# A change to a kernel

A Trainium2 kernel in Tile. Each change is traced through the code before it is run; then its result is given, and at the end why.

## The inputs

From the reference program:

~~~python
D_MODEL = 1024
BATCH = 1
SEQ = 512
DEPTH = 2
CHUNK = 64
HEAD_DIM = 64
N_MIX_HEADS = D_MODEL // HEAD_DIM
MEM_HEADS = 4
SELF_HEADS = N_MIX_HEADS - MEM_HEADS
SWA_KV_HEADS = 3
SWA_GROUP = SELF_HEADS // SWA_KV_HEADS
WINDOW = 128
WINDOW_CHUNKS = WINDOW // CHUNK
ROT_DIM = HEAD_DIM // 4
ROT_HALF = ROT_DIM // 2
ROPE_THETA = 500000.0
FOX_BLOCK = 128
MEM_LEN = 256
D_FF = ((8 * D_MODEL // 3 + 127) // 128) * 128
N_EXPERTS = 8
TOP_K = 2
EXPERT_BLOCK = 128
LN_EPS = 1e-5
NEG = -1e30
ATTN_SCALE = HEAD_DIM ** -0.5
DN_ALPHA = (2.0 * DEPTH) ** 0.25
DN_BETA = (8.0 * DEPTH) ** -0.25
N_SWA_LAYERS = (DEPTH + 1) // 2
N_FOX_LAYERS = DEPTH // 2
SWA_IN = (SELF_HEADS + 2 * SWA_KV_HEADS + MEM_HEADS) * HEAD_DIM
FOX_IN = (3 * SELF_HEADS + MEM_HEADS) * HEAD_DIM + SELF_HEADS
kernel_name = "hybrid_swa_fox_memxattn_deepnorm_moe"
_drawn_inputs = setup_inputs
def setup_inputs(seed: int = 0) -> dict:
    key = jax.random.key(seed)
    ks = jax.random.split(key, 20)
    nrm = jax.random.normal
    f32 = jnp.float32
    x = nrm(ks[0], (BATCH, SEQ, D_MODEL), f32)
    mem = nrm(ks[1], (BATCH, MEM_LEN, D_MODEL), f32)
    offset = jax.random.randint(ks[2], (BATCH, 1), 0, 1 << 16, dtype=jnp.int32)
    positions = offset + jnp.arange(SEQ, dtype=jnp.int32)[None, :]
    sd = D_MODEL ** -0.5
    sf = D_FF ** -0.5
    return {
        "x": x,
        "mem": mem,
        "positions": positions,
        "w_in_swa": nrm(ks[3], (N_SWA_LAYERS, D_MODEL, SWA_IN), f32) * sd,
        "attn_sinks": nrm(ks[4], (N_SWA_LAYERS, SELF_HEADS), f32) * 0.5,
        "w_in_fox": nrm(ks[5], (N_FOX_LAYERS, D_MODEL, FOX_IN), f32) * sd,
        "b_forget": jax.random.uniform(ks[6], (N_FOX_LAYERS, SELF_HEADS), f32, 1.0, 4.0),
        "w_mem_kv": nrm(ks[7], (DEPTH, D_MODEL, 2 * MEM_HEADS * HEAD_DIM), f32) * sd,
        "w_out": nrm(ks[8], (DEPTH, D_MODEL, D_MODEL), f32) * sd * DN_BETA,
        "ln_attn_g": 1.0 + 0.02 * nrm(ks[9], (DEPTH, D_MODEL), f32),
        "ln_attn_b": 0.02 * nrm(ks[10], (DEPTH, D_MODEL), f32),
        "w_ffn_in": nrm(ks[11], (N_SWA_LAYERS, D_MODEL, 2 * D_FF), f32) * sd,
        "w_ffn_out": nrm(ks[12], (N_SWA_LAYERS, D_FF, D_MODEL), f32) * sf * DN_BETA,
        "w_router": nrm(ks[13], (N_FOX_LAYERS, D_MODEL, N_EXPERTS), f32) * sd,
        "b_router": 0.01 * nrm(ks[14], (N_FOX_LAYERS, N_EXPERTS), f32),
        "w_exp_in": nrm(ks[15], (N_FOX_LAYERS, N_EXPERTS, D_MODEL, 2 * D_FF), f32) * sd,
        "w_exp_out": nrm(ks[16], (N_FOX_LAYERS, N_EXPERTS, D_FF, D_MODEL), f32) * sf * DN_BETA,
        "ln_ffn_g": 1.0 + 0.02 * nrm(ks[17], (DEPTH, D_MODEL), f32),
        "ln_ffn_b": 0.02 * nrm(ks[18], (DEPTH, D_MODEL), f32),
    }
def setup_inputs(seed=0):
    import zlib
    import numpy as np
    out = dict(_drawn_inputs(seed))
    spreads = {}
    factors = {'attn_sinks': 39.954, 'b_router': 3.446}
    for name, (base, spread) in spreads.items():
        noise = np.random.default_rng([zlib.crc32(name.encode()), seed]).standard_normal(out[name].shape)
        drawn = base * np.exp(spread * noise) if base else spread * noise
        out[name] = __import__('jax').numpy.asarray(drawn.astype(out[name].dtype))
    for name, factor in factors.items():
        out[name] = (out[name] * factor).astype(out[name].dtype)
    return out
~~~

## The kernel

This version passes the check below. Parts that the changes do not touch are left out, as marked.

~~~python
import math
from contextlib import ExitStack
import concourse.bass as bass
import concourse.tile as tile
from concourse import mybir
from concourse._compat import with_exitstack
FT = mybir.dt.float32
BF = mybir.dt.bfloat16
FH = mybir.dt.float16
I32 = mybir.dt.int32
AF = mybir.ActivationFunctionType
OP = mybir.AluOpType
AX = mybir.AxisListType
PSUM = bass.MemoryType.PSUM
D = 1024
S = 512
NT = S // 128
# ... lines 18 to 20 left out
HD = 64
NH = 12
MH = 4
ML = 256
NEXP = 8
ALPHA = 4.0 ** 0.25
EPS = 1e-5
NEG = -1e30
# ... lines 29 to 36 left out
SW = 256.0
SX = 4.0
SM = 16.0
SA = 16.0
SQ = 8.0
SV = 8.0
SP = 4096.0
SG = 32768.0
DS = 1.0 / (SX * SW)
# ... lines 46 to 52 left out
CMAX = max(CAP)
# ... lines 54 to 56 left out
KEEP = 1
PRE = 4
LDV = 2
NQK = 3
# ... lines 61 to 69 left out
class Weights:
    only = 0
    def __init__(self, nc, raw, hl):
        self.nc, self.raw, self.hl = nc, raw, hl
        self.first, self.chunks = [0], []
# ... lines 75 to 77 left out
        self.deep, self.more = None, 0
# ... lines 79 to 81 left out
        self.deep, self.more = pool, n
    def add(self, *parts):
        for src, n in parts:
# ... lines 85 to 88 left out
    def load(self):
        while self.dma < len(self.chunks):
# ... lines 91 to 102 left out
            src = c[0]() if callable(c[0]) else c[0]
# ... lines 104 to 108 left out
        self.only = self.dma + n
        self.load()
        self.only = 0
    def upper(self, force):
# ... lines 113 to 128 left out
        self.wait.append((t[:, p:e], h[:, p:e], l[:, p:e], e == c[1]))
# ... lines 130 to 133 left out
    def lower(self):
        src, h, l, end = self.wait.pop(0)
        self.nc.vector.scalar_tensor_tensor(l, src, SW, h, op0=OP.mult, op1=OP.subtract)
# ... lines 137 to 140 left out
        for _ in range(n):
# ... lines 142 to 152 left out
class View:
    def __init__(self, w, u, which, n, base=0):
        self.w, self.u, self.which, self.n, self.base = w, u, which, n, base
    def __getitem__(self, i):
# ... lines 157 to 164 left out
        lo, hi = c.start or 0, self.n if c.stop is None else c.stop
# ... lines 166 to 174 left out
def trunk_kernel(ctx, tc, x, mem, positions, w_in_swa, attn_sinks, w_in_fox, b_forget, w_mem_kv, w_out,
# ... lines 176 to 178 left out
    base = ctx.enter_context(tc.tile_pool(name="base", bufs=1))
# ... lines 180 to 187 left out
    def bank(name="A"):
        return ps.tile([128, 512], FT, name="bk", tag="A", bufs=4)
    def bank2():
        return ps.tile([128, 2, 512], FT, name="bk2", tag="S", bufs=2)
    def high(o, i, scale=1.0):
        nc.scalar.activation(o, i, AF.Copy, scale=scale)
    def low(o, i, scale, h):
        nc.vector.scalar_tensor_tensor(o, i, scale, h, op0=OP.mult, op1=OP.subtract)
# ... lines 196 to 199 left out
    def phase(name):
        st = ExitStack()
        return st, st.enter_context(tc.tile_pool(name=name, bufs=1, side="right", reuse_waits="tile"))
    W = Weights(nc, rawp, hlp)
# ... lines 204 to 234 left out
    def exp_src(e):
        if isinstance(e, int):
            wi, wo = w_exp_in[0, e], w_exp_out[0, e]
        else:
            wi, wo = [w[0][bass.ds(e, 1)].rearrange("o f c -> (o f) c") for w in (w_exp_in, w_exp_out)]
        return wsrc(wi), wsrc(wo)
    expert = {0: 0}
    def exp_of(s, which):
        if s not in expert:
            expert[s] = nc.sync.value_load(eid[0:1, s:s + 1], min_val=0, max_val=NEXP - 1)
        return exp_src(expert[s])[which]
    u_ei, u_eo = [], []
    W.from_ = len(W.chunks)
    def add_exp(s, which, *parts):
        return W.add(*((lambda s=s, k=k, c=c: exp_of(s, which)[:, k[0]:k[1], c[0]:c[1]],
                        (k[1] - k[0]) * (c[1] - c[0])) for k, c in parts))
    for s in range(NEXP):
        u_ei.append([add_exp(s, 0, *[((k, k + 4), (c, c + 512)) for k in (0, 4)])
                     for q in range(QUADS) for c in (512 * q, FF + 512 * q)])
        u_ei[s].append(add_exp(s, 0, *[((0, KD), (c + 512 * QUADS, c + 512 * QUADS + 256)) for c in (0, FF)]))
        if s < LAST:
            u_eo.append([add_exp(s, 1, *[((k, k + 2), (0, D)) for k in range(k0, min(k0 + 4, KF), 2)])
                         for k0 in range(0, KF, 4)])
        else:
            u_eo.append([add_exp(s, 1, ((k0, k1), (c, c + 512)), ((k1, k0 + kn), (c, c + 512)))
                         for c in (0, 512) for k0, kn in KG for k1 in (k0 + (kn + 1) // 2,)])
    eps = {}
    for sc in (1.0, SM * SW, SA * SW):
        eps[1.0 / sc] = base.tile([128, 1], FT, name=f"eps{len(eps)}")
        nc.gpsimd.memset(eps[1.0 / sc], EPS * sc * sc)
    jp = base.tile([128, 128], I32, name="jp")
    nc.gpsimd.iota(jp, pattern=[[1, 128]], base=0, channel_multiplier=-1)
    identf = base.tile([128, 128], FT, name="identf")
    nc.vector.tensor_scalar(identf, jp, 0.0, None, op0=OP.is_equal)
    identb = base.tile([128, 128], BF, name="identb")
    nc.vector.tensor_scalar(identb, jp, 0.0, None, op0=OP.is_equal)
    xtok = base.tile([128, NT, D], FT, name="xtok")
    xT = (xTp.tile([128, KD, S], FH, name="xTh"), xTp.tile([128, KD, S], FH, name="xTl"))
    memT = (memp.tile([128, KD, ML], FH, name="memTh"), memp.tile([128, KD, ML], FH, name="memTl"))
    xr = x[0].rearrange("(t p) d -> p t d", p=128)
    def grid(pool, name, pattern, n, cm=0, at=base):
        v = pool.tile([128, CMAX], I32, name="tmp_i")[:, :n]
        nc.gpsimd.iota(v, pattern=pattern, base=0, channel_multiplier=cm)
# ... lines 278 to 280 left out
    def router_consts(pool):
        R = {}
        R["iota_c"] = grid(pool, "iota_c", [[1, CMAX]], CMAX)
        R["iota8"] = grid(pool, "iota8", [[1, NEXP]], NEXP)
        tid = base.tile([128, NT, 2], FH, name="tid")
# ... lines 286 to 289 left out
        for name, op in (("below", OP.is_gt), ("upto8", OP.is_ge)):
            R[name] = base.tile([128, NEXP, NEXP], FT, name=name)
            nc.vector.tensor_scalar(R[name], diff, 0.0, None, op0=op)
        R["first"] = base.tile([128, NEXP], FT, name="first")
        nc.vector.tensor_scalar(R["first"], R["iota8"], -1.0, None, op0=OP.mult)
        nc.vector.memset(R["first"][:, 0:1], FAR * NEXP)
        R["room"] = base.tile([128, NEXP, NT], FT, name="room")
# ... lines 297 to 300 left out
        nc.vector.tensor_scalar(R["spare"], R["spare"], -float(S), None, op0=OP.add)
        R["full"] = base.tile([128, NEXP, NT], FT, name="full")
# ... lines 303 to 306 left out
        for name, v in (("crow", CAP), ("turn", TURN)):
            R[name] = base.tile([128, NEXP], FT, name=name)
            for s in range(NEXP):
                nc.vector.memset(R[name][:, s:s + 1], float(v[s]))
        R["before"] = base.tile([128, 128], BF, name="before")
        nc.vector.tensor_scalar(R["before"], jp, 0.0, None, op0=OP.is_gt)
        R["ones"] = base.tile([128, 128], BF, name="ones")
# ... lines 314 to 316 left out
        R["wr"] = [base.tile([128, KD, NEXP], FH, name=n) for n in ("wrh", "wrl")]
        nc.vector.tensor_scalar(R["wr"][0], wrt, SW, None, op0=OP.mult)
        low(R["wr"][1], wrt, SW, R["wr"][0])
        R["br"] = base.tile([128, NEXP], FT, name="br")
        nc.gpsimd.dma_start(R["br"], bass.AP(tensor=b_router.tensor, offset=b_router.offset,
                                             ap=[[0, 128], [1, NEXP]]))
        return R
    def transposed(src, dst, t, before=lambda q: None):
        for q in range(2):
            before(q)
            b = bank()
            bv = b.rearrange("p (k n) -> p k n", n=128)
            for k in range(4):
                nc.tensor.transpose(bv[:, k, :], src[:, (4 * q + k) * 128:(4 * q + k + 1) * 128], identf)
            o = (slice(None), slice(4 * q, 4 * q + 4), slice(t * 128, (t + 1) * 128))
            high(dst[0][o], bv, SX)
# ... lines 333 to 355 stand in the diff
            o = lnp.tile([128, D], FT, **(kw or {"name": name}))
            eng.dma_start(o, bass.AP(tensor=w.tensor, offset=w.offset, ap=[[0, 128], [1, D]]))
            t.append(o)
        return t
    def res_half(t, h, src, s, st):
        o = xtok[:, t, h * 512:(h + 1) * 512]
        nc.vector.scalar_tensor_tensor(o, o, ALPHA / s, src, op0=OP.mult, op1=OP.add)
        nc.vector.bn_stats(st[:, 6 * h:6 * h + 6], o)
    def res_quarter(t, q, src, s, st):
        o = xtok[:, t, q * 256:(q + 1) * 256]
        nc.vector.scalar_tensor_tensor(o, o, ALPHA / s, src, op0=OP.mult, op1=OP.add)
# ... lines 367 to 379 left out
    def centre(o, mean, gb, n, h):
        c = slice(h * 512, h * 512 + 512)
        nc.vector.scalar_tensor_tensor(o[:, c], o[:, c], mean, gb[0][:n, c], op0=OP.subtract, op1=OP.mult)
# ... lines 383 to 406 left out
            for h in range(2):
                stretch(o, w[:, 3], gb, n, h)
    def att_scores(it):
# ... lines 410 to 431 stand in the diff
        it["w"] = w
        nc.vector.tensor_reduce(w[:, 0], sv, axis=AX.X, op=OP.max)
        if it["sink"] is not None:
            nc.vector.scalar_tensor_tensor(w[:, 1], w[:, 0], CS, it["sink"], op0=OP.mult, op1=OP.max)
            nc.vector.tensor_scalar(w[:, 1], w[:, 1], -1.0, None, op0=OP.mult)
            nc.vector.tensor_add(w[:, 4], it["sink"], w[:, 1])
        else:
            nc.vector.tensor_scalar(w[:, 1], w[:, 0], -CS, None, op0=OP.mult)
    def att_exp(it):
        nh, nk, sv, w = it["nh"], it["nk"], it["S"], it["w"]
        p = it["pool"].tile([128, 1024], FT, name="P", bufs=3)
        it["P"] = p[:, :nh * nk].rearrange("p (h n) -> p h n", h=nh)
        for h in range(nh):
            nc.scalar.activation(it["P"][:, h, :], sv[:, h, :], AF.Exp, bias=w[:, 1, h:h + 1], scale=CS,
                                 accum_out=w[:, 2, h:h + 1])
        if it["sink"] is not None:
            nc.scalar.activation(w[:, 4], w[:, 4], AF.Exp)
    def att_norm(it):
        w = it["w"]
        den = w[:, 2]
        if it["sink"] is not None:
# ... lines 453 to 455 left out
        for h in range(it["nh"]):
            if h >= PN:
                nc.gpsimd.tensor_mul(it["P"][:, h, :], it["P"][:, h, :],
                                     w[:, 5, h:h + 1].to_broadcast([128, it["nk"]]))
            else:
                nc.vector.tensor_scalar(it["P"][:, h, :], it["P"][:, h, :], w[:, 5, h:h + 1], None, op0=OP.mult)
    def att_trans(it):
        nh, nkb = it["nh"], it["nk"] // 128
        h_ = it["pool"].tile([128, 8, 128], FH, name="PTh", bufs=2)
        l_ = it["pool"].tile([128, 8, 128], FH, name="PTl", bufs=2)
        it["PT"] = (h_, l_)
        lows = []
        for j0 in range(0, nh * nkb, 4):
            n = min(4, nh * nkb - j0)
            b = bank().rearrange("p (k n) -> p k n", n=128)
            for j in range(n):
                hh, kb = divmod(j0 + j, nkb)
                nc.tensor.transpose(b[:, j, :], it["P"][:, hh, kb * 128:(kb + 1) * 128], identf)
# ... lines 474 to 477 left out
    def att_out(it, mixT):
        nh, nkb = it["nh"], it["nk"] // 128
        h_, l_ = it["PT"]
        o = bank().rearrange("p (k n) -> p k n", n=128)
        for pr in range(nh // 2):
            for kb in range(nkb):
                for p in range(3):
                    for half in range(2):
                        hh = 2 * pr + half
                        vh, vl = it["v"](hh, kb)
                        nc.tensor.matmul(o[64 * half:64 * half + 64, pr, :], vl if p == 2 else vh,
                                         (l_ if p == 1 else h_)[:, it["order"].index(hh) * nkb + kb, :],
                                         start=kb == 0 and p == 0, stop=kb == nkb - 1 and p == 2)
        m = (slice(None), slice(it["blk"], it["blk"] + nh // 2), slice(it["b"] * 128, it["b"] * 128 + 128))
        sc = SM / (SP * SV)
        high(mixT[0][m], o[:, :nh // 2, :], sc)
        low(mixT[1][m], o[:, :nh // 2, :], sc, mixT[0][m])
    class Att:
        def __init__(self, mixT, order):
            self.order = order
            self.s = [None, None, None]
            self.m = mixT
        def step(self, it=None, fill=()):
# ... lines 501 to 508 left out
            todo = {"W": lambda: W.tick(2), "w": lambda: W.tick(1), "F": lambda: run(fill),
                    "L": lambda: run(lows)}
            if it:
                todo.update(S=lambda: att_scores(it), M=maxima)
            if a:
                todo["N"] = lambda: att_norm(a)
            if b:
                todo["T"] = lambda: lows.extend(att_trans(b))
            if c:
                todo["O"] = lambda: att_out(c, self.m)
            for stage in self.order:
                if stage in todo:
                    todo[stage]()
            self.s = [it, a, b]
# ... lines 523 to 531 stand in the diff
            wh, wl = unit(u, 512)
            b = bank()[:, :ML]
# ... lines 534 to 541 stand in the diff
            c = slice(m * 128, m * 128 + 128)
            for k in range(KD):
                mm3(b, memT[0][:, k, c], memT[1][:, k, c], wh[:, k, 256:], wl[:, k, 256:], k == 0, k == KD - 1)
            high(VM[0][:, m, :], b, DS * SV)
            low(VM[1][:, m, :], b, DS * SV, VM[0][:, m, :])
            if m == 1:
                W.free(u)
        return [lambda: kpair(0), lambda: kpair(1), lambda: vtile(0), lambda: vtile(1)]
    def qc_proj(wh, wl, c0, Qm):
        for p in range(MH // 2):
            b = bank()
# ... lines 553 to 559 stand in the diff
        s = 1.0 / (SM * SW)
        wh, wl = unit(us[h], 512)
        c = slice(t * 128, t * 128 + 128)
        halved = last and t == NT - 1
        if h == 0:
            sts[t] = small.tile([128, 24], FT, name="st24", bufs=1) if halved else small.tile([128, 12], FT, name="st")
        n = 256 if halved and h else 512
        b = [bank() for _ in range(512 // n)]
# ... lines 568 to 579 left out
        if h == 0:
            if t > LDV and us is u_o0:
# ... lines 582 to 590 left out
    def finish(us, mixT, gb, left, *f):
        for t, h in left:
            out_half(us, mixT, gb, t, h, *f)
    mix0, mp = phase("mix0")
# ... lines 595 to 601 stand in the diff
    mr = mem[0].rearrange("(t p) d -> p t d", p=128)
    for t in range(2):
        nc.sync.dma_start(memtok[t], mr[:, t, :])
    W.load_n(2)
    for t in range(NT):
        nc.sync.dma_start(xtok[:, t, :], xr[:, t, :])
    W.load()
# ... lines 609 to 615 stand in the diff
    nc.vector.memset(smask[64:128, 0:64], NEG)
    ang = sp.tile([128, NT, 8], FT, name="ang")
    sin = sp.tile([128, NT, 8], FT, name="sin")
    cos = sp.tile([128, NT, 8], FT, name="cos")
    n1 = sp.tile([128, NT, 8], FT, name="n1")
    posf = sp.tile([128, NT], FT, name="posf")
    def reduce_turns(parts):
        nc.vector.tensor_scalar(n1, ang, 1.0 / TWO_PI, None, op0=OP.mult)
        nc.vector.tensor_scalar(n1, n1, MAGIC, None, op0=OP.add)
        nc.vector.tensor_scalar(n1, n1, MAGIC, None, op0=OP.subtract)
        for c in parts:
# ... lines 627 to 635 stand in the diff
            b = bank().rearrange("p (k n) -> p k n", n=128)
            for k in range(4):
                nc.tensor.transpose(b[:, k, :], memtok[t][:, (4 * q + k) * 128:(4 * q + k + 1) * 128], identf)
            o = (slice(None), slice(4 * q, 4 * q + 4), slice(t * 128, (t + 1) * 128))
            high(memT[0][o], b, SX)
            low(memT[1][o], b, SX, memT[0][o])
    m0 = mem_kv(u_m0, memT, KM0, VM0)
    for i, f in enumerate(m0):
        f()
# ... lines 645 to 650 stand in the diff
    reduce_turns((C1, C2, C3))
    nc.vector.tensor_scalar(ang, ang, PI_F, -PI_F, op0=OP.min, op1=OP.max)
    nc.scalar.activation(sin, ang, AF.Sin)
# ... lines 654 to 656 left out
    def v_proj(t):
        wh, wl = unit(u_a, 448)
        b = bank()[:, :192]
# ... lines 660 to 662 left out
        high(V[0][:, t, :], b, DS * SV)
        low(V[1][:, t, :], b, DS * SV, V[0][:, t, :])
# ... lines 665 to 667 left out
    qc_proj(*unit(u_a, 448), 192, Qm)
    W.free(u_a)
    def rope_proj(u, c0, n, t):
        wh, wl = unit(u, 448 if u == u_k else 512)
        b = bank()[:, :n]
# ... lines 673 to 676 left out
        nh = n // HD
        twice = c0 >= 256 and u == u_k
        qk = sp.tile([128, 6, HD], FT, name="qk", bufs=2 + KEEP)
        bv = b.rearrange("p (h d) -> p h d", d=HD)
        if twice:
            nh *= 2
            nc.scalar.activation(qk.rearrange("p (h i) d -> p h i d", i=2),
                                 bv[:, :, None, :].to_broadcast([128, nh // 2, 2, HD]), AF.Copy, scale=DS * SQ)
        else:
            nc.scalar.activation(qk[:, :nh], bv, AF.Copy, scale=DS * SQ)
        r = sp.tile([128, 4, 6, 8], FT, name="rope", bufs=1)
        r1, r2 = qk[:, :nh, 0:8], qk[:, :nh, 8:16]
        cb = cos[:, t, None, :].to_broadcast([128, nh, 8])
        sb = sin[:, t, None, :].to_broadcast([128, nh, 8])
        nc.gpsimd.tensor_mul(r[:, 0, :nh], r1, cb)
        nc.gpsimd.tensor_mul(r[:, 1, :nh], r2, sb)
        nc.gpsimd.tensor_mul(r[:, 2, :nh], r2, cb)
        nc.gpsimd.tensor_mul(r[:, 3, :nh], r1, sb)
        nc.gpsimd.tensor_sub(r1, r[:, 0, :nh], r[:, 1, :nh])
        nc.gpsimd.tensor_add(r2, r[:, 2, :nh], r[:, 3, :nh])
        return qk
    def rope_evac(g, qk, t):
        c = slice(t * 128, t * 128 + 128)
        b = bank().rearrange("p (k n) -> p k n", n=128)
        if g is None:
            for k in range(3):
                nc.tensor.transpose(b[:, k, :], qk[:, 2 * k:2 * k + 2, :].rearrange("p i d -> p (i d)"), identf)
# ... lines 704 to 723 stand in the diff
    part = {"k": (u_k, 256, 192), "2": (u_k, 0, 256), "0": (u_q, 0, 256), "1": (u_q, 256, 256)}
    def swa_fill(which):
        g, t = which[0], int((which + "0")[1])
        if g == "o":
            flush()
            return out_half(u_o0, mixT, gb0, *out_left.pop(0), turn0)
# ... lines 730 to 736 stand in the diff
        if t == NT - 1 and g in (1, 2):
            W.free(u)
    def flush(keep=0):
# ... lines 740 to 742 left out
    def swa_all():
        yield from mem_items(Qm, KM0, VM0, sp, 6)
        yield from swa_items(2)
        for pair in zip(swa_items(0), swa_items(1)):
            yield from pair
        yield from (None,) * 3
# ... lines 749 to 751 left out
    gb0 = ln_load(sp, ln_attn_g[0], ln_attn_b[0])
    for it, p in zip(swa_all(), plan, strict=True):
        att.step(it, [lambda w=w: swa_fill(w) for w in p] or [flush])
    finish(u_o0, mixT, gb0, out_left, turn0)
    sw.close()
    mix0.close()
    zx, zp = phase("first")
    XA = [zp.tile([128, KD, CMAX], FH, name=f"xa{i}") for i in range(2)]
    cx, cp = phase("masks")
    cmask = cp.tile([128, 128], BF, name="cmask")
    nc.vector.tensor_scalar(cmask, jp, 0.0, NEG, op0=OP.is_gt, op1=OP.mult)
# ... lines 763 to 777 stand in the diff
        av = fp.tile([128, S], FT, name="av", bufs=2)
        nc.scalar.activation(sa, b[:, 0, :], AF.Silu, scale=DS)
        nc.vector.scalar_tensor_tensor(av, b[:, 1, :], DS * SA, sa, op0=OP.mult, op1=OP.mult)
        high(actT[0][:, j, :], av)
        low(actT[1][:, j, :], av, 1.0, actT[0][:, j, :])
        W.tick(1)
    for i, u in enumerate(u_fi):
        wh, wl = unit(u, 256)
        if i == 0:
            bb = [bank2(), bank2()]
            for t in range(NT):
# ... lines 789 to 791 left out
                for jj in range(2):
                    f = slice(jj * 128, jj * 128 + 128)
                    for s in range(2):
                        for k in range(KD):
                            mm3(bb[jj][:, s, c], wh[:, s, k, f], wl[:, s, k, f], xT[0][:, k, c], xT[1][:, k, c],
                                k == 0, k == KD - 1)
                W.tick(1)
            for jj in range(2):
                gate_evac(jj, bb[jj])
# ... lines 801 to 811 left out
    R = router_consts(fp)
    selectors()
    gb = ln_load(fp, ln_ffn_g[0], ln_ffn_b[0])
    total = nc.dram_tensor("expert_sums", (S + CMAX, D), FT).ap()
    zero = fp.tile([128, D], FT, name="zero")
    nc.gpsimd.memset(zero, 0.0)
    for r in range(0, S + CMAX, 128):
# ... lines 819 to 821 left out
    sts = [small.tile([128, 12], FT, name="st") for _ in range(NT)]
    for h in range(2):
        if h == 0:
            acc = [bank() for _ in range(NT)]
        else:
            b4 = [bank2() for _ in range(NT // 2)]
# ... lines 828 to 851 left out
    Vx = (mp.tile([128, NT, NH * HD], FH, name="Vxh"), mp.tile([128, NT, NH * HD], FH, name="Vxl"))
    KM1, VM1 = mem_tiles(mp)
    fl = mp.tile([128, NT, NH], FT, name="fl")
    bf = mp.tile([128, NH], FT, name="bf")
    mixT = (mp.tile([128, KD, S], FH, name="mixTh"), mp.tile([128, KD, S], FH, name="mixTl"))
    nc.gpsimd.dma_start(bf, bass.AP(tensor=b_forget.tensor, offset=b_forget.offset, ap=[[0, 128], [1, NH]]))
    m1 = mem_kv(u_m1, memT, KM1, VM1)
    for ch in BO:
        if ch == "m":
            m1.pop(0)()
        else:
# ... lines 863 to 869 stand in the diff
        b = bank()
        for lo, n, o in ((0, 256, 0), (512, NH, 256)):
            for k in range(KD):
                mm3(b[:, o:o + n], xT[0][:, k, c], xT[1][:, k, c], wh[:, k, lo:lo + n], wl[:, k, lo:lo + n],
                    k == 0, k == KD - 1)
        high(Vx[0][:, t, 512:], b[:, :256], DS * SV)
        low(Vx[1][:, t, 512:], b[:, :256], DS * SV, Vx[0][:, t, 512:])
        nc.vector.scalar_tensor_tensor(fl[:, t, :], b[:, 256:256 + NH], DS, bf, op0=OP.mult, op1=OP.add)
        W.tick(1)
    qc_proj(wh, wl, 256, Qm)
    W.free(u_xv2)
    fe = op.tile([128, NT, NH], FT, name="ch")
# ... lines 882 to 906 stand in the diff
        def f():
            wh, wl = unit(u_xv1, 512)
            c = slice(t * 128, t * 128 + 128)
            b = bank()
            for k in range(KD):
                mm3(b, xT[0][:, k, c], xT[1][:, k, c], wh[:, k, :], wl[:, k, :], k == 0, k == KD - 1)
            high(Vx[0][:, t, :512], b, DS * SV)
            low(Vx[1][:, t, :512], b, DS * SV, Vx[0][:, t, :512])
# ... lines 915 to 921 left out
    QK = {}
    done = []
    def qk_fill(p, which, t0=0, t1=S):
        def f():
            if p < 4:
                wh, wl = unit(u_xk if which else u_xq, 512)
                c = slice(p * 128, p * 128 + 128)
            else:
# ... lines 930 to 946 stand in the diff
                done.append(t1 - t0)
            if sum(done) == 2 * S:
# ... lines 949 to 963 stand in the diff
    x2d = nc.dram_tensor("x2_rows", (S, D), FT).ap()
    V3 = [128, NT, NEXP]
    V4 = [128, NT, NEXP, NEXP]
    V2 = [128, NEXP, NEXP]
    iota_c, iota8, tid, below, upto8 = [R[n] for n in ("iota_c", "iota8", "tid", "below", "upto8")]
    crow, room, full, spare, turn, first, before, ones, wr, br = [
        R[n] for n in ("crow", "room", "full", "spare", "turn", "first", "before", "ones", "wr", "br")]
# ... lines 971 to 976 left out
    lg, rank, posm = [base.tile(V3, FT, name=n) for n in ("lg", "rank", "posm")]
    selb = base.tile(V3, BF, name="selb")
    pT = {}
    def route(t, b=None):
        nc.scalar.dma_start(x2d[t * 128:(t + 1) * 128, :], xtok[:, t, :])
        b = (bank() if b is None else b)[:, :NEXP]
# ... lines 983 to 985 left out
        nc.vector.scalar_tensor_tensor(lg[:, t, :], b, DS, br, op0=OP.mult, op1=OP.add)
    def ranks(t0, t1, g4, e4):
# ... lines 988 to 990 left out
        cross(g4[:, c], lo_, hi_, OP.is_gt)
        cross(e4[:, c], lo_, hi_, OP.is_equal)
# ... lines 993 to 996 left out
        nc.vector.tensor_scalar(posm[:, c], rank[:, c], 1.0, FAR, op0=OP.is_gt, op1=OP.mult)
    def rows_of(i, t):
        return xT[i][:, 2 * t:2 * t + 2, :]
    def pair(t, h):
        c = slice(512 * h, 512 * h + 512)
        x = xtok[:, t, c]
        high(rows_of(0, t)[:, h, :], x)
        nc.gpsimd.tensor_sub(rows_of(1, t)[:, h, :], x, rows_of(0, t)[:, h, :])
    def turn1(t):
        pT[t] = op.tile([128, 2, KD, 128], FH, name="P", bufs=3)
        transposed(xtok[:, t, :], (pT[t][:, 0], pT[t][:, 1]), 0, lambda q: pair(t, q))
    def rank_tmp():
        tmp = op.tile([128, 1024], FT, name="P", bufs=3).rearrange("p (i t a b) -> p i t a b", i=4, t=NT, b=NEXP)
# ... lines 1010 to 1023 left out
    def choose(js, ts):
        for j in js:
            i, k = divmod(j, KD)
            for t in ts:
                v = rows_of(i, t)[:, k // 4, k % 4 * 128:k % 4 * 128 + 128]
                o = xe_out[i][:, k // 4, k % 4 * CM:k % 4 * CM + CM]
                nc.tensor.matmul(o, v, oh_[0][:, t, :CM], start=k % 4 == 0 and t == 0, stop=t == NT - 1,
                                 skip_group_check=True)
                if C0 > CM:
                    o = xe_out[2][:, j * (C0 - CM):(j + 1) * (C0 - CM)]
                    nc.tensor.matmul(o, v, oh_[0][:, t, CM:C0], start=j == 0 and t == 0, stop=t == NT - 1,
                                     skip_group_check=True)
# ... lines 1036 to 1046 left out
    def aside(t, h, k):
# ... lines 1048 to 1057 left out
        if (t, h, k) == (3, 1, 11):
            oh_.append(op.tile([128, NT, CMAX], FH, name="PTh", bufs=2))
# ... lines 1060 to 1071 left out
        for ch in n:
# ... lines 1073 to 1085 left out
    order = [(p, h, w) for p in range(4) for h in range(2) for w in (1, 0)]
    order += [(p, h, w) for h in range(2) for p in (4, 5) for w in (1, 0)]
    for it, n in zip(fox_all(), FOXC.split(), strict=True):
# ... lines 1089 to 1120 left out
    def fetch(pool, oh, n, rows_too=True):
        b = bank()
        idx = pool.tile([128, 2], I32, name="idx", bufs=2)
        to = pool.tile([128, 2], I32, name="to", bufs=2)
        rows = []
# ... lines 1126 to 1161 left out
    def gate_pair(pool, C, w, xe, act, i, tick, nj=2):
# ... lines 1163 to 1172 left out
        sa = pool.tile([128, 4, CMAX], FT, name="sa", bufs=nj)[:, :nj]
        j = slice(nj * i, nj * i + nj)
        def first():
# ... lines 1176 to 1184 left out
    def down_group(C, w, act, acc, k0, kn, tick):
        wh, wl = w
        for d in range(4):
            f = slice(d * 128, d * 128 + 128)
            o = acc[d // 2][:, (d % 2) * C:(d % 2) * C + C]
            for k in range(kn):
                kk = k0 + k
                first = kk == 0 and d % 2 == 0
# ... lines 1193 to 1197 left out
    def block4(C, u, xe, b, tick):
        wh, wl = unit(u, 512)
        for kk in (0, 4):
            for f in range(4):
                o = b[:, f // 2, (f % 2) * C:(f % 2) * C + C]
                c = slice(f * 128, f * 128 + 128)
                for k in range(kk, kk + 4):
                    first = k == 0 and f % 2 == 0
                    nc.tensor.matmul(o, wh[:, k, c], xe[0][:, k, :C], start=first, stop=False, skip_group_check=True)
                    nc.tensor.matmul(o, wh[:, k, c], xe[1][:, k, :C], start=False, stop=False, skip_group_check=True)
                    nc.tensor.matmul(o, wl[:, k, c], xe[0][:, k, :C], start=False, stop=k == KD - 1,
                                     skip_group_check=True)
# ... lines 1210 to 1222 left out
    def down_wide(C, u, act, acc, k0, kn, tick):
        wh, wl = unit(u, D)
        for j in range(0, kn, 2):
            for d in range(KD):
                c = slice(d * 128, d * 128 + 128)
                o = acc[d // 2][:, (d % 2) * C:(d % 2) * C + C]
                for k in (j, j + 1):
                    kk = k0 + k
                    first = kk == 0 and d % 2 == 0
                    nc.tensor.matmul(o, wh[:, k, c], act[0][:, kk, :C], start=first, stop=False, skip_group_check=True)
                    nc.tensor.matmul(o, wh[:, k, c], act[1][:, kk, :C], start=False, stop=False, skip_group_check=True)
                    nc.tensor.matmul(o, wl[:, k, c], act[0][:, kk, :C], start=False, stop=kk == KF - 1,
                                     skip_group_check=True)
# ... lines 1236 to 1262 left out
    def down_direct(C, w, act, acc, k0, kn, tick, cols=((0, 512),), between=None):
# ... lines 1264 to 1290 left out
    cnt, key, slot, cntS, nits, cum8 = [small_t(n, [128, NEXP]) for n in ("cnt", "key", "slot", "cntS", "nits", "cum8")]
    ose = small_t("ose", V2)
    more = small_t("more", [128, NEXP, NT])
# ... lines 1294 to 1321 left out
    sel = [small_t("sel1", V3), small_t("sel2", V3)]
    t3 = small_t("t3", V3)
    pr = small_t("pr", [128, 8, NT])
# ... lines 1325 to 1327 left out
    parts = small_t("parts", [128, NT, NEXP, 3], FH)
# ... lines 1329 to 1361 left out
    with tc.For_i(0, nit) as _:
# ... lines 1363 to 1366 left out
        nc.vector.tensor_reduce(nits, more, axis=AX.X, op=OP.add)
# ... lines 1368 to 1397 left out
        rows, b, _, to = fetch(lp, oh, n)
# ... lines 1399 to 1512 left out
        at(L6, 5, lambda t=t: token_sums(t))
# ... lines 1514 to 1524 left out
    for s in range(NEXP):
        C = CAP[s]
        act = [mx.tile([128, KF, CMAX], FH, name=f"act{i}", bufs=1) for i in range(2)]
        for i, u in enumerate(u_ei[s]):
            if i < 2 * QUADS:
                if i % 2 == 0:
                    sa = mx.tile([128, 4, CMAX], FT, name="sa", bufs=2)
# ... lines 1532 to 1593 left out
def kernel(**inputs):
# ... lines 1595 to 1599 left out
    for name in _INS:
        a = np.ascontiguousarray(inputs[name])
        arrays[f"in_{name}_dram"] = a
        args.append(nc.dram_tensor(f"in_{name}_dram", a.shape, mybir.dt.from_np(a.dtype), kind="ExternalInput").ap())
    args.append(nc.dram_tensor("out_0_dram", (1, S, D), FT, kind="ExternalOutput").ap())
# ... lines 1605 to 1608 left out
~~~

## The check

Each version is built for the chip and then run in the instruction-level simulator with its race detector on. The run must end, and the outputs must be finite and agree with the reference within bounds. A version can fail by a data race, a semaphore race, a deadlock, NaN or inf, wrong values, a read of memory that it has not written, or a refusal by the build. The simulator fills memory that was never written with NaN and refuses most reads of bytes that still belong to an earlier tile. Tile gives a tile its slot at its first write; tiles of one tag take their slots in the order in which the code first writes them, while other ready work may be reordered; a deadlock over slots is found when the kernel is built. The race detector takes semaphore waits and drains, with what follows from them, as order. Queue order serves between TensorE's matmuls and transposes, except in the row-tile case below; on another engine it does not order a compute instruction's write after an earlier compute instruction's read, whatever the distance. It also counts as data races, when nothing orders them, two engines on one PSUM bank and 32-partition quadrant, reads included; two matmuls from different row tiles of one tiling mode into one bank and quadrant; and two Pool instructions in which different Q7 cores both read or both write the same 16 partitions, the cores being counted from each operand's start partition. A wait on an engine's compute instruction covers its earlier compute instructions. Most reads of SBUF or PSUM bytes last written under another tensor's name are refused, padding included.

## Change 1, to the kernel above

~~~diff
--- before.py
+++ after.py
@@ -333,23 +333,9 @@
             low(dst[1][o], bv, SX, dst[0][o])
     def halves(half):
         return slice(64 * half, 64 * half + 64), slice(64 - 64 * half, 128 - 64 * half)
-    def q_evac(Q, i, n, src, sc, cols):
-        todo = []
-        for half in range(2):
-            a, b = halves(half)
-            idx = slice(i + half, i + half + 2 * n - 1, 2) if n > 1 else i + half
-            todo.append((Q[a, idx, cols], Q[b, idx, cols], src(half)))
-        for h, _, s in todo:
-            high(h, s, sc)
-        for h, l, s in todo:
-            low(l, s, sc, h)
-    def k_evac(KH, KL, heads, src, sc, cols):
-        for half in range(2):
-            for r in halves(half):
-                high(KH[r, heads(half), cols], src(half), sc)
-        for half in range(2):
-            a = halves(half)[0]
-            low(KL[a], src(half), sc, KH[a, heads(half), cols])
+    def pair_evac(T, i, src, cols):
+        high(T[0][:, i, cols], src, DS * SQ)
+        low(T[1][:, i, cols], src, DS * SQ, T[0][:, i, cols])
     def ln_load(lnp, g, b, eng=nc.scalar, **kw):
         t = []
         for name, w in (("lng", g), ("lnb", b)):
@@ -410,22 +396,19 @@
         nh, nk = it["nh"], it["nk"]
         b2 = bank2()
         it["S"] = b2.rearrange("p a n -> p (a n)").rearrange("p (h n) -> p h n", h=nh)[:, :, :nk]
-        bank_of = lambda i: i * 2 // nh
-        for i in range(nh):
-            h = it["order"][i]
-            o = it["S"][:, i, :]
-            first = i == 0 or bank_of(i) != bank_of(i - 1)
-            nc.tensor.matmul(o, it["q"](h), it["kh"](h), start=first, stop=False, skip_group_check=True)
-            for lo, n, a, bb in it["add"](h):
-                nc.tensor.matmul(o[:, lo:lo + n], a, bb, start=False, stop=False, skip_group_check=True)
-            if it["rows"] is None:
-                nc.tensor.matmul(o, it["q"](h), it["kl"](h), start=False, stop=True, skip_group_check=True)
-        if it["rows"] is not None:
-            for i in sorted(range(nh), key=lambda i: i % (nh // 2)):
-                h = it["order"][i]
-                a = it["rows"](h)
-                nc.tensor.matmul(it["S"][:, i, :], it["q"](h)[a], it["kl"](h)[a], start=False, stop=True,
-                                 skip_group_check=True)
+        for pr in range(nh // 2):
+            both = [(half, it["S"][:, pr + half * nh // 2, :], it["parts"](2 * pr + half)) for half in range(2)]
+            n = len(both[0][2])
+            for j in range(n):
+                for half, o, parts in both:
+                    if parts[j] is None:
+                        continue
+                    lo, m, r, a, c = parts[j]
+                    r = halves(r)[0]
+                    nc.tensor.matmul(o[:, lo:lo + m], a[r], c[r], start=pr == 0 and j == 0, stop=j == n - 1,
+                                     skip_group_check=True)
+    def products(h, nk, Q, K):
+        return [(0, nk, h % 2, Q[i], K[k]) for i, k in ((0, 0), (1, 0), (0, 1))]
     def att_max(it):
         nh, sv = it["nh"], it["S"]
         w = small.tile([128, 6, nh], FT, name="attw", tag=f"attw{nh}")
@@ -523,9 +506,8 @@
     def mem_items(Qm, KM, VM, sp, blk0):
         for b in range(NT):
             bq = slice(b * 128, b * 128 + 128)
-            yield dict(nh=MH, nk=ML, order=(0, 2, 1, 3), rows=lambda h: halves(h % 2)[0], pool=sp, sink=None, b=b,
-                       blk=blk0, add=lambda h: [], q=lambda h, bq=bq: Qm[h // 2][:, h % 2, bq],
-                       kh=lambda h: KM[0][:, h, :], kl=lambda h: KM[1][:, h // 2, :],
+            yield dict(nh=MH, nk=ML, order=(0, 2, 1, 3), pool=sp, sink=None, b=b, blk=blk0,
+                       parts=lambda h, bq=bq: products(h, ML, [q[:, h // 2, bq] for q in Qm], [k[:, h // 2, :] for k in KM]),
                        v=lambda h, kb: [v[:, kb, h * HD:h * HD + HD] for v in VM])
     def mem_kv(u, memT, KM, VM):
         def kpair(p):
@@ -534,8 +516,7 @@
             c = slice(p * 128, p * 128 + 128)
             for k in range(KD):
                 mm3(b, wh[:, k, c], wl[:, k, c], memT[0][:, k, :], memT[1][:, k, :], k == 0, k == KD - 1)
-            k_evac(KM[0], KM[1][:, p, :], lambda hf: 2 * p + hf, lambda hf: b[64 * hf:64 * hf + 64, :], DS * SQ,
-                   slice(0, ML))
+            pair_evac(KM, p, b, slice(0, ML))
         def vtile(m):
             wh, wl = unit(u, 512)
             b = bank()[:, :ML]
@@ -553,7 +534,7 @@
             c = slice(c0 + p * 128, c0 + p * 128 + 128)
             for k in range(KD):
                 mm3(b, wh[:, k, c], wl[:, k, c], xT[0][:, k, :], xT[1][:, k, :], k == 0, k == KD - 1)
-            q_evac(Qm[p], 0, 1, lambda hf: b[64 * hf:64 * hf + 64, :], DS * SQ, slice(0, S))
+            pair_evac(Qm, p, b, slice(0, S))
             W.tick(2)
     sts = {}
     def out_half(us, mixT, gb, t, h, turn, last=None):
@@ -595,7 +576,7 @@
     mixT = (mp.tile([128, KD, S], FH, name="mixTh"), mp.tile([128, KD, S], FH, name="mixTl"))
     sw, sp = phase("swa")
     def mem_tiles(pool):
-        return ((pool.tile([128, MH, ML], FH, name="KMh"), pool.tile([128, MH // 2, ML], FH, name="KMl")),
+        return ((pool.tile([128, MH // 2, ML], FH, name="KMh"), pool.tile([128, MH // 2, ML], FH, name="KMl")),
                 (pool.tile([128, 2, ML], FH, name="VMh"), pool.tile([128, 2, ML], FH, name="VMl")))
     KM0, VM0 = mem_tiles(sp)
     memtok = [sp.tile([128, D], FT, name="P", bufs=3) for _ in range(2)]
@@ -609,7 +590,8 @@
     pos = sp.tile([128, NT], I32, name="pos")
     nc.gpsimd.dma_start(pos, positions[0].rearrange("(t p) -> p t", p=128))
     sinks = sp.tile([128, NH], FT, name="sinks")
-    nc.gpsimd.dma_start(sinks, bass.AP(tensor=attn_sinks.tensor, offset=attn_sinks.offset, ap=[[0, 128], [1, NH]]))
+    sinks_in = sp.tile([128, NH], FT, name="sinks_in")
+    nc.gpsimd.dma_start(sinks_in, bass.AP(tensor=attn_sinks.tensor, offset=attn_sinks.offset, ap=[[0, 128], [1, NH]]))
     smask = sp.tile([128, 256], BF, name="smask")
     nc.vector.memset(smask, 0.0)
     nc.vector.memset(smask[0:64, 192:256], NEG)
@@ -627,9 +609,10 @@
             nc.vector.scalar_tensor_tensor(ang, n1, -c, ang, op0=OP.mult, op1=OP.add)
     KH = sp.tile([128, 3, S], FH, name="KH")
     KL = sp.tile([128, 3, S], FH, name="KL")
+    KHL = (KH, KL)
     V = (sp.tile([128, NT, 192], FH, name="Vh"), sp.tile([128, NT, 192], FH, name="Vl"))
     Qm = sp.tile([128, 4, S], FH, name="Q4", bufs=3)
-    Qm = [Qm[:, 0:2], Qm[:, 2:4]]
+    Qm = (Qm[:, 0:2], Qm[:, 2:4])
     Qg = {}
     for t in range(2):
         for q in range(2):
@@ -645,6 +628,8 @@
         W.tick(2)
         transposed(xtok[:, i, :], xT, i)
     nc.vector.tensor_copy(posf, pos)
+    nc.vector.tensor_copy(sinks.rearrange("p (g x y) -> p g x y", x=2, y=2),
+                          sinks_in.rearrange("p (g y x) -> p g x y", x=2, y=2))
     for j in range(8):
         nc.vector.tensor_scalar(ang[:, :, j], posf, INV_FREQ[j], None, op0=OP.mult)
     reduce_turns((C1, C2, C3))
@@ -704,20 +689,22 @@
             high(KH[:, :, c], b[:, :3, :])
             low(KL[:, :, c], b[:, :3, :], 1.0, KH[:, :, c])
         else:
-            for k in range(4):
-                nc.tensor.transpose(b[:64, k, :], qk[:, k, :], identf)
-            high(Qg[g][0:64, :, c], b[0:64])
-            low(Qg[g][64:128, :, c], b[0:64], 1.0, Qg[g][0:64, :, c])
+            for k in range(2):
+                nc.tensor.transpose(b[:, k, :], qk[:, 2 * k:2 * k + 2, :].rearrange("p i d -> p (i d)"), identf)
+            high(Qg[g][0][:, :, c], b[:, :2, :])
+            low(Qg[g][1][:, :, c], b[:, :2, :], 1.0, Qg[g][0][:, :, c])
     def swa_items(g):
         for b in range(NT):
             bq = slice(b * 128, b * 128 + 128)
             k0 = max(b - 1, 0)
             nk = 128 * (b + 1 - k0)
             kc = slice(k0 * 128, k0 * 128 + nk)
-            yield dict(nh=4, nk=nk, order=range(4), rows=None, pool=sp, b=b, blk=2 * g,
-                       sink=sinks[:, 4 * g:4 * g + 4], add=lambda h, nk=nk: [(0, nk, identb, smask[:, 256 - nk:])],
-                       q=lambda h, bq=bq: Qg[g][:, h, bq],
-                       kh=lambda h, kc=kc: KH[:, g, kc], kl=lambda h, kc=kc: KL[:, g, kc],
+            def parts(h, bq=bq, kc=kc, nk=nk):
+                edges = [(nk - 64, 64, 0, identb, smask[:, 192:]), (0, 64, 1, identb, smask[:, :64]) if nk > 128 else None]
+                return products(h, nk, [q[:, h // 2, bq] for q in Qg[g]], [k[:, g, kc] for k in KHL]) + \
+                    (edges[::-1] if h % 2 else edges)
+            yield dict(nh=4, nk=nk, order=(0, 2, 1, 3), parts=parts, pool=sp, b=b, blk=2 * g,
+                       sink=sinks[:, 4 * g:4 * g + 4],
                        v=lambda h, kb, k0=k0: [v[:, k0 + kb, g * HD:g * HD + HD] for v in V])
     att = Att(mixT, ORDS)
     late = []
@@ -730,7 +717,8 @@
         u, c0, n = part[g]
         g = None if g == "k" else int(g)
         if t == 0 and g is not None:
-            Qg[g] = sp.tile([128, 4, S], FH, name="Q4", bufs=3)
+            q = sp.tile([128, 4, S], FH, name="Q4", bufs=3)
+            Qg[g] = (q[:, 0:2], q[:, 2:4])
         qk = rope_proj(u, c0, n, t)
         flush(KEEP)
         late.append(lambda: rope_evac(g, qk, t))
@@ -763,15 +751,23 @@
     upto = cp.tile([128, 256], FT, name="upto")
     nc.vector.tensor_scalar(upto[:, 0:128], jp, 0.0, None, op0=OP.is_ge)
     nc.vector.memset(upto[:, 128:], 1.0)
-    sel = cp.tile([96, NH, 128], BF, name="sel")
+    sel = cp.tile([128, NH, 128], BF, name="sel")
+    share = cp.tile([128, 3], FT, name="share")
     fx, fp = phase("ffn")
     def selectors():
         for h in range(0, NH, 6):
-            seli = fp.tile([96, 6, 128], I32, name="sa", bufs=2)
-            nc.gpsimd.iota(seli, pattern=[[1, 6], [0, 128]], base=h, channel_multiplier=-1)
-            for i in range(3):
-                r = slice(32 * i, 32 * i + 32)
-                nc.vector.tensor_scalar(sel[r, h:h + 6], seli[r], -32.0 * i, None, op0=OP.is_equal)
+            seli = fp.tile([128, 6, 128], I32, name="sa", bufs=2)
+            nc.gpsimd.iota(seli, pattern=[[-1, 3], [-64, 2], [0, 128]], base=-(h // 2), channel_multiplier=1)
+            o = sel[:, h:h + 6]
+            nc.vector.tensor_scalar(o, seli, 0.0, None, op0=OP.is_equal)
+            for i in range(1, 3):
+                nc.vector.scalar_tensor_tensor(o, seli, 6.0 * i, o, op0=OP.is_equal, op1=OP.add)
+        row = fp.tile([128, 2, 3], I32, name="av", bufs=2)
+        nc.gpsimd.iota(row, pattern=[[-64, 2], [-6, 3]], base=0, channel_multiplier=1)
+        in_ = fp.tile([128, 2, 2, 3], FT, name="sa", bufs=2)
+        nc.vector.tensor_scalar(in_[:, 0], row, 0.0, None, op0=OP.is_ge)
+        nc.vector.scalar_tensor_tensor(in_[:, 1], row, 6.0, in_[:, 0], op0=OP.is_lt, op1=OP.mult)
+        nc.vector.tensor_add(share, in_[:, 1, 0], in_[:, 1, 1])
     actT = (fp.tile([128, KF, S], FH, name="actTh"), fp.tile([128, KF, S], FH, name="actTl"))
     def gate_evac(j, b):
         sa = fp.tile([128, 6 * 128], FT, name="sa", bufs=2)[:, :S]
@@ -863,7 +859,7 @@
             transposed(xtok[:, int(ch), :], xT, int(ch))
     memx.close()
     fo, op = phase("fox")
-    Qm = [op.tile([128, 2, S], FH, name=n, bufs=NQK) for n in ("Qx", "KHx")]
+    Qm = [op.tile([128, 2, S], FH, name=n, bufs=NQK) for n in ("Qx", "Kx")]
     wh, wl = unit(u_xv2, 524)
     for t in range(NT):
         c = slice(t * 128, t * 128 + 128)
@@ -882,25 +878,31 @@
     nc.vector.scalar_tensor_tensor(fe, fl, -1.0, fl, op0=OP.mult, op1=OP.max)
     nc.scalar.activation(fe, fe, AF.Exp, scale=-1.0)
     nc.scalar.activation(fe, fe, AF.Ln, bias=1.0)
-    CB = op.tile([96, S], BF, name="CB")
-    lf = op.tile([128, NT, 96], FT, name="PTl", bufs=2)
+    CB = op.tile([128, S], BF, name="CB")
+    lf = op.tile([128, NT, 128], FT, name="PTl", bufs=2)
     nc.gpsimd.memset(lf, 0.0)
     def log_f():
-        for i in range(3):
-            nc.vector.scalar_tensor_tensor(lf[:, :, 32 * i:32 * i + NH], fl, 0.0, fe, op0=OP.min, op1=OP.subtract)
+        for a in range(2):
+            for i in range(3):
+                r = 64 * a + 6 * i
+                nc.vector.scalar_tensor_tensor(lf[:, :, r:r + 6], fl[:, :, a::2], 0.0, fe[:, :, a::2], op0=OP.min,
+                                               op1=OP.subtract)
     def cums():
-        b = bank()[:96, :]
+        b = bank()
         for i in range(NT):
             for j in range(i, NT):
                 m = slice(0, 128) if i == j else slice(128, 256)
                 nc.tensor.matmul(b[:, 128 * j:128 * j + 128], lf[:, i, :], upto[:, m], start=i == 0 and j == 0,
                                  stop=i == NT - 1, skip_group_check=True)
-        cf = op.tile([96, S], FT, name="P", bufs=3)
+        cf = op.tile([128, S], FT, name="P", bufs=3)
         nc.scalar.activation(cf, b, AF.Copy, scale=-1.0 / CS)
-        ch = op.tile([96, S], BF, name="ch")
+        ch = op.tile([128, S], BF, name="ch")
         for i in range(3):
             nc.vector.tensor_copy(ch, cf)
-            nc.vector.tensor_copy(CB[32 * i:32 * i + 32, :], ch[32 * i:32 * i + 32, :])
+            if i == 0:
+                nc.vector.tensor_scalar(CB, ch, share[:, 0:1], None, op0=OP.mult)
+            else:
+                nc.vector.scalar_tensor_tensor(CB, ch, share[:, i:i + 1], CB, op0=OP.mult, op1=OP.add)
             if i < 2:
                 nc.vector.tensor_sub(cf, cf, ch)
     def v_fill(t):
@@ -930,17 +932,14 @@
                 wh, wl = [w[:, which] for w in unit(u_xqk, 256)]
                 c = slice((p - 4) * 128, (p - 4) * 128 + 128)
             if p not in QK:
-                QK[p] = [op.tile([128, 2, S], FH, name=n, bufs=NQK) for n in ("Qx", "KHx")]
-                QK[p].append(op.tile([128, S], FH, name="KLx", bufs=NQK))
+                QK[p] = [op.tile([128, 2, S], FH, name=n, bufs=NQK) for n in ("Qx", "Kx")]
             b = bank()[:, :t1 - t0]
             r = slice(t0, t1)
             for k in range(KD):
                 mm3(b, wh[:, k, c], wl[:, k, c], xT[0][:, k, r], xT[1][:, k, r], k == 0, k == KD - 1)
-            src = lambda hf: b[64 * hf:64 * hf + 64, :]
-            if which:
-                k_evac(QK[p][1], QK[p][2][:, r], lambda hf: hf, src, DS * SQ, r)
-            else:
-                q_evac(QK[p][0], 0, 1, src, DS * SQ, r)
+            o = QK[p][which]
+            high(o[:, 0, r], b, DS * SQ)
+            low(o[:, 1, r], b, DS * SQ, o[:, 0, r])
             if which and p == 3 and t1 == S:
                 W.free(u_xk)
             if p == 5:
@@ -949,15 +948,15 @@
                 W.free(u_xqk)
         return f
     def fox_items(p):
-        q, kh, kl = QK[p]
+        Q, K = QK[p]
         for b in range(NT):
             bq = slice(b * 128, b * 128 + 128)
             nk = 128 * (b + 1)
-            yield dict(nh=2, nk=nk, order=range(2), rows=lambda h: halves(h)[0], pool=op, sink=None, b=b, blk=p,
-                       add=lambda h, nk=nk, b=b: [(0, nk, sel[:, 2 * p + h, :], CB[:, :nk]),
-                                                  (128 * b, 128, identb, cmask)],
-                       q=lambda h, bq=bq: q[:, h, bq],
-                       kh=lambda h, nk=nk: kh[:, h, :nk], kl=lambda h, nk=nk: kl[:, :nk],
+            def parts(h, bq=bq, nk=nk, b=b):
+                return products(h, nk, [Q[:, i, bq] for i in range(2)], [K[:, i, :nk] for i in range(2)]) + \
+                    [(0, nk, h, sel[:, 2 * p + h, :], CB[:, :nk])] + \
+                    [(128 * b, 128, r, identb, cmask) for r in ((0, 1), (1, 0))[h]]
+            yield dict(nh=2, nk=nk, order=range(2), parts=parts, pool=op, sink=None, b=b, blk=p,
                        v=lambda h, kb: [v[:, kb, (2 * p + h) * HD:(2 * p + h) * HD + HD] for v in Vx])
     att = Att(mixT, ORDX)
     vs = list(range(NT))
~~~

### Trace

1. Hunks in order.
- `q_evac`/`k_evac` become `pair_evac`: 128-partition high/low copies into `T[0]`, `T[1]`.
- `att_scores`: every score matmul is now K=64 on rows `halves(r)[0]`, into `bank2()` slot `pr + half*nh//2`.
- `mem_items`, `kpair`, `qc_proj`, `mem_tiles`: pair layout, `KMh` shrinks to [128,2,256].
- `sinks_in` is new; `sinks` is a permuted copy.
- `KHL`, tuple `Qm`, `Qg[g]` as (high, low) views of tag Q4.
- `rope_evac`: two pair transposes. `swa_items`: order (0,2,1,3), mask `edges`.
- `sel` on 128 partitions, new `share`, tags sa and av.
- `CB`, `lf`, `cf`, `ch` on 128; `log_f`, `cums` rewritten.
- Tags Qx/Kx, KLx removed; `fox_items` parts.

2. Banks in `att_scores`. `S` is 1024 fp32 split by `h=nh`. For nh=4 a slot is 256 columns: slots 0,1 are bank 0, slots 2,3 bank 1. Half 0 writes slot pr (bank 0), half 1 slot pr+2 (bank 1). For nh=2 slot 0 is bank 0, slot 1 bank 1. `products` uses r = h%2 = half, so for the products bank 0 gets row tile 0 (partitions 0-63) and bank 1 row tile 64. Slot contents for nh=4 are heads 0,2,1,3, equal to `order`.

3. Start flags. `start=pr == 0 and j == 0` fires once per bank, on the first matmul of each half. The Trainium skill, PSUM — Partial Sum Buffer, states that first_mm clears the bits of the whole bank, and that later groups on disjoint columns then overwrite. pr=1, j=0 writes columns 256.. with bits clear and covers all nk columns, so it overwrites; the remaining parts add. Mem items have only products, so each bank there sees one row tile.

4. Swa edges: does a bank see two row tiles? `edges = [(nk-64,64,0,...), (0,64,1,...) if nk > 128 else None]`, reversed for odd h. First item, b=0, nk=128:
- even h: j=3 is r=0 into bank 0, j=4 is None. Bank 0 holds row 0 only.
- odd h: j=3 is None, j=4 is `(64, 64, 0, identb, smask[:, 192:])`, r=0, into bank 1.
Bank 1 received j=0,1,2 from row tile 64 and now receives a matmul from row tile 0. `identb[0:64]` has 128 columns, so the output covers all four quadrants, and columns 64:128 overlap the products' output.

5. Middle and last trips, b=1..3, nk=256. Issue order for pr=0:
- j=2: bank 0 row 0, bank 1 row 64
- j=3: bank 0 row 0 (cols 192:256), bank 1 row 64 (cols 0:64)
- j=4: bank 0 row 64 (cols 0:64), bank 1 row 0 (cols 192:256)
- pr=1, j=0: bank 0 row 0, bank 1 row 64
Both banks swap row tile at j=4 and again at the next pr. The reversal keeps the two matmuls of one j on different rows and banks, but each bank is still written by both row tiles, two instructions apart.

6. Is there a wait between them? The check counts two matmuls from different row tiles of one tiling mode into one bank and quadrant as a race, and queue order does not serve across row tiles. All these matmuls are K=64, M=128, one mode. The PSUM page quotes that different row tiles cannot use one bank at the same time and that software has to synchronise them. The loop holds only `nc.tensor.matmul` calls; between two TensorE instructions Tile gives queue order only, with this case left to the author. Operands `identb` and `smask` were written long before; a wait on them is a wait on VectorE's writes and does not cover an earlier matmul. The mem items ran first on other `bank2` tiles. So for head 9 in `swa_items(2)`, b=0, the j=4 matmul on row tile 0 and the j=2 matmul on row tile 64 write bank 1 unordered.

7. What the removed block did. With `rows=None` the old swa matmuls were all K=128. With `rows`, the sorted loop sent i to rows by h%2: mem slots 0,1 (heads 0,2) row 0, slots 2,3 row 64; fox slot h row h. Each bank had a single 64-row tile plus full-array matmuls. That separation is gone for the masks.

8. Fox parts repeat the pattern. `[(128*b,128,r,identb,cmask) for r in ((0,1),(1,0))[h]]`: h=0 sends r=0 then r=1 into bank 0 on the same columns, h=1 sends r=1 then r=0 into bank 1. The same conflict arises on every fox item, later in the run.

9. Mask values. `identb[0:64]` against `smask[0:64,192:]` adds NEG to queries 0-63 on the last 64 keys and zero elsewhere; r=1 handles `smask[64:128,0:64]`. Both match the memsets. The two `cmask` halves sum to the full mask.

10. Sinks. Output index g,x,y = 4g+2x+y takes input 4g+2y+x: slots 0..3 get heads 0,2,1,3, as the slots need. `sinks_in` is written by its DMA before the copy, and `sinks` is fully written by that copy.

11. Q/K layout. `rope_evac` puts head 2k on partitions 0-63 and 2k+1 on 64-127; `q[:, h//2]` with rows h%2 picks it. KH holds the duplicated kv head on both halves through `twice`. Products are QhKh, QlKh, QhKl. `Qm = (Qm[:,0:2], Qm[:,2:4])` is read as high and low, as `pair_evac` writes it; in fox the high part is under Qx and the low part under Kx, each [128,2,S]. `low` has one SBUF input and one PSUM input, which is legal for VectorE.

12. Selectors. `seli` = p - h/2 - a - 64b for head h+2a+b. `sel` is 1 at p = 64b + pair + {0,6,12}. `log_f` writes column 64a+6i+m from head 2m+a, so the rows agree. `share[:, i]` is 1 where 0 <= p-64a-6i < 6. `CB` accumulates ch times share; each row has at most one nonzero term, so bf16 is exact, and unused rows are zero from the `lf` memset. Fox reads `sel[r]`, `CB[r]` with r=h, the half that holds those rows.

13. Tags. sa with bufs=2 now carries two `seli` and `in_`; each `seli` is released after its three reads. `lf` is 4*128*4 = 2048 bytes, equal to PTl's 8*128*2. Qx/Kx keep bufs=3, and removing KLx and halving KMh frees space; growth elsewhere is tens of bytes. The `plan` and FOXC lines are left out.

14. Weighing. Layouts, flags, masks and selectors close. The one fault is the row-tile mix within a bank, present on every schedule since it lies in TensorE program order with no wait. It is met first at the swa item g=2, b=0, odd head, j=4, and again in every later swa and fox item. The race detector is expected to report it as a PSUM data race; a pass would need a wait that no printed line provides.

Verdict before the run: it fails with a data race (chance of passing: 22 in 100).

### Result

The version failed with a data race.

~~~text
PsumBankConflict: PSUM bank conflict (core 0): PE WRITE(bk2_1123) and the earlier PE WRITE(bk2_1123) both use PSUM bank 5, partitions 0-31, and nothing orders them: the earlier instruction is PE instruction #1150 and engine PE is only synchronized with PE instructions through #1079. PSUM collision: two Tensor Engine matmuls from different row tiles (stationary operands at SBUF partitions 64 and 0, tiling mode 64x128) write the same PSUM bank quadrant (partitions 0-127 and 0-127) without ordering. The PE array runs different row tiles of one tiling mode concurrently; on trn2 this is NRT error 1004 (PSUM_COLLISION) at 4 or more fp32 columns per matmul and silently wrong sums at 1-2 columns.
Prior Instruction I-1129 :  PE Matmult out=[dt.float32@bk2_1123_set+512:[[1024, 128], [1, 128]]] in=[dt.float16@KL_136_set+99328:[[1536, 64], [1, 128]], dt.float16@Q4_636_set+131072:[[2048, 64], [1, 128]]] start_tensor_calc=False stop_tensor_calc=False tile_size=(64, 128) tile_position=(64, 0) ldweights=False 
Current Instruction I-1131 :  PE Matmult out=[dt.float32@bk2_1123_set+576:[[1024, 128], [1, 64]]] in=[dt.bfloat16@smask_126_set+192:[[256, 64], [1, 64]], dt.bfloat16@identb_88_set:[[128, 64], [1, 128]]] start_tensor_calc=False stop_tensor_calc=True tile_size=(64, 128) tile_position=(0, 0) ldweights=False 
~~~

## Trying a fix

Steps 4 and 6 found it: I-1129 is the `KL` product on row tile 64 at bk2_1123+512, I-1131 the `smask` edge on row tile 0 at +576. Step 8's `cmask` halves repeat it. Both masks need the full array, whose rows cover every query without a second row tile.

~~~diff
--- before.py
+++ after.py
@@ -402,8 +402,6 @@
             for j in range(n):
                 for half, o, parts in both:
-                    if parts[j] is None:
-                        continue
                     lo, m, r, a, c = parts[j]
-                    r = halves(r)[0]
+                    r = slice(0, 128) if r is None else halves(r)[0]
                     nc.tensor.matmul(o[:, lo:lo + m], a[r], c[r], start=pr == 0 and j == 0, stop=j == n - 1,
                                      skip_group_check=True)
@@ -701,7 +699,6 @@
             kc = slice(k0 * 128, k0 * 128 + nk)
             def parts(h, bq=bq, kc=kc, nk=nk):
-                edges = [(nk - 64, 64, 0, identb, smask[:, 192:]), (0, 64, 1, identb, smask[:, :64]) if nk > 128 else None]
                 return products(h, nk, [q[:, h // 2, bq] for q in Qg[g]], [k[:, g, kc] for k in KHL]) + \
-                    (edges[::-1] if h % 2 else edges)
+                    [(0, nk, None, identb, smask[:, 256 - nk:])]
             yield dict(nh=4, nk=nk, order=(0, 2, 1, 3), parts=parts, pool=sp, b=b, blk=2 * g,
                        sink=sinks[:, 4 * g:4 * g + 4],
@@ -956,5 +953,5 @@
                 return products(h, nk, [Q[:, i, bq] for i in range(2)], [K[:, i, :nk] for i in range(2)]) + \
                     [(0, nk, h, sel[:, 2 * p + h, :], CB[:, :nk])] + \
-                    [(128 * b, 128, r, identb, cmask) for r in ((0, 1), (1, 0))[h]]
+                    [(128 * b, 128, None, identb, cmask)]
             yield dict(nh=2, nk=nk, order=range(2), parts=parts, pool=op, sink=None, b=b, blk=p,
                        v=lambda h, kb: [v[:, kb, (2 * p + h) * HD:(2 * p + h) * HD + HD] for v in Vx])
~~~

Each score bank now sees one 64-row tile plus full-array masks, as the passing version had. The masks add the same values once to the same columns, and no tile grows. New is the order: in swa items 64-row products of the second pair follow a full-array mask in the same bank, which is a different tiling mode and so outside the rule. The rewritten selectors, `share` and `CB` were built but perhaps not yet simulated, so a hidden later fault is the main risk. Chance of passing: 84 in 100.

The patched version passed the check.

The pass confirms that no race remains in either masked path; no run tested the swa and fox hunks apart, and the patched version was not run on a chip. It cures the fault and keeps the 64-row products, giving up the 64-row masks. "Both masks need the full array" is false: 64-row masks on each head's own rows, with the identity and mask rows of both query halves placed there, would keep each bank to one row tile. "As the passing version had" fails for swa: `rows=None` gave no 64-row tile. The order that the try calls new is new in swa items only, since fox already ran 64-row `kl` products after `cmask`; new in both is a full-array mask after 64-row products.

## Why change 1 failed

The rule comes from the message and from the Trainium skill, PSUM — Partial Sum Buffer: different row tiles of one tiling mode must not write one bank and quadrant unsynchronised. Before the change the `identb`/`smask` and `identb`/`cmask` matmuls used all 128 rows, and the 64-row `kl` products of the mem and fox items kept to one row tile per bank, so no two row tiles of one mode shared a bank. A chip is exposed as well: the page reports error 1004 at 4 or more columns, and this write has 64 (not run).

The trace in hindsight. Steps 4 and 6 decided it, and both hold. They named the reported pair before the run.

The message answers step 6's question whether a wait lies between them: PE was synchronised only through #1079, and the earlier matmul is #1150.

Steps 5 (nk=256) and 8 (fox masks) describe the same fault at later sites. The failing run reported one pair, so those sites were not shown by a message. The patched version has neither. Step 13 noted the left-out `plan` and FOXC lines without resting the verdict on them.

To carry over. When score matmuls are cut to 64-row tiles, list the row tile of every matmul into each PSUM bank, mask and bias additions included. Two row tiles of one tiling mode in one bank and quadrant need a wait or an explicit drain between them, since TensorE queue order does not cover them.
